# A change to a kernel

A Trainium2 kernel in raw Bass. Each change is traced through the code before it is run; then its result is given, and at the end why.

## The inputs

From the reference program:

~~~python
D_MODEL = 1024
BATCH = 1
SEQ = 256
DEPTH = 1
GRID_W = 64
CTX_LEN = 256
MIX_WIDTH = D_MODEL
POOL_WIDTH = MIX_WIDTH // 2
N_POOL_GROUPS = 4
POOL_GROUP_DIM = POOL_WIDTH // N_POOL_GROUPS
POOL_WINDOWS = (2, 4, 8, 16)
ATTN_WIDTH = MIX_WIDTH - POOL_WIDTH
N_HEADS = 8
HEAD_DIM = ATTN_WIDTH // N_HEADS
NA_KH = 8
NA_KW = 16
NA_QB = 16
NA_KB = 32
NA_NCB = GRID_W // NA_QB
D_FF = 4 * D_MODEL
N_MOD = 6
EPS = 1e-6
CHUNK = 64
A_HEADS = D_MODEL // 128
A_HEAD_DIM = 64
A_LEFT_CHUNKS = 8
A_BAND = A_LEFT_CHUNKS + 1
A_MAX_REL = 128
B_HEADS = D_MODEL // 128
B_Q_LORA = D_MODEL // 4
B_KV_LORA = D_MODEL // 8
B_NOPE = 64
B_ROPE = 32
B_V_DIM = 64
B_QK_DIM = B_NOPE + B_ROPE
ROPE_THETA = 10000.0
Q_BLOCK = 128
A_WIDTH = A_HEADS * A_HEAD_DIM
B_WIDTH = B_HEADS * B_V_DIM
D_MIX = A_WIDTH + B_WIDTH
IN_COLS = 3 * A_WIDTH + B_Q_LORA + B_KV_LORA + B_ROPE
D_FF_2 = ((8 * D_MODEL // 3 + 127) // 128) * 128
NEG_INF = -1e30
_drawn_inputs = setup_inputs
def setup_inputs(seed=0):
    out = dict(first_inputs(seed))
    for name, value in second_inputs(seed + 1).items():
        if name != "x":
            out[name + "_2"] = value
    return out
def setup_inputs(seed=0):
    import zlib
    import numpy as np
    out = dict(_drawn_inputs(seed))
    spreads = {}
    factors = {'rpb': 8.0,
     'ffn1_norm_2': 2.842,
     'mix_norm_2': 4.282,
     'a_q_norm_2': 8.0,
     'a_k_norm_2': 8.0,
     'b_q_lat_norm_2': 8.0,
     'b_kv_lat_norm_2': 6.834,
     'b_q_nope_norm_2': 8.0,
     'b_q_rope_norm_2': 8.0,
     'b_k_nope_norm_2': 8.0,
     'b_k_rope_norm_2': 8.0,
     'ffn2_norm_2': 2.886}
    for name, (base, spread) in spreads.items():
        noise = np.random.default_rng([zlib.crc32(name.encode()), seed]).standard_normal(out[name].shape)
        drawn = base * np.exp(spread * noise) if base else spread * noise
        out[name] = __import__('jax').numpy.asarray(drawn.astype(out[name].dtype))
    for name, factor in factors.items():
        out[name] = (out[name] * factor).astype(out[name].dtype)
    return out
~~~

## The kernel

This version passes the check below. Parts that the changes do not touch are left out, as marked.

~~~python
from contextlib import ExitStack
import numpy as np
import concourse.bass as bass
from concourse import mybir
F32 = mybir.dt.float32
F32R = mybir.dt.float32r
ALU = mybir.AluOpType
ACT = mybir.ActivationFunctionType
AX_X = mybir.AxisListType.X
P = 128
D = 1024
KT = D // P
L = 256
# ... lines 14 to 22 left out
for _name, _n in [("ident", 128), ("cc", 16), ("b_sh1", 8), ("b_sc1", 8), ("b_sh2", 8), ("b_sc2", 8),
                  ("g_mix", 8), ("g_mlp", 8), ("pool_scale", 4), ("g_ffn1", 8), ("g_mix2", 8), ("g_ffn2", 8),
                  ("g_aq", 1), ("g_ak", 1), ("g_bq", 1), ("g_bk", 1), ("g_ql", 2), ("g_kvl", 1),
                  ("invd", 16), ("pool_w", 512), ("mask", 512), ("g_qr", 32), ("g_kr", 32), ("cos2", 64),
# ... lines 27 to 30 left out
EARLY = COLS["pool_w"][0]
# ... lines 32 to 94 left out
    def do(self, fn, *after):
        self.n += 1
        self.items.append((fn, after, True))
        return (self.sem, self.n)
# ... lines 99 to 104 left out
        for fn, after, counts in self.items:
# ... lines 106 to 112 left out
def build(nc, t):
    ctx = ExitStack()
    with ctx:
# ... lines 116 to 124 left out
        Th = sb("Th", [P, KT, 512], F32R)
        Tl = sb("Tl", [P, KT, 512], F32R)
        G1 = sb("G1", [P, D])
        G2 = sb("G2", [P, D])
# ... lines 129 to 131 left out
        PT = [sb(f"PT{i}", [P, 4, L]) for i in range(2)]
        big = sb("big", [P, 11776])
        st = sb("st", [P, 1152])
        ones = sb("ones", [P, P])
        ps = [ctx.enter_context(nc.psum_tensor(f"ps{i}", [P, 512], F32)) for i in range(8)]
        pe, act, dve, pool, sp = (Queue(sem("s_" + n)) for n in ("pe", "act", "dve", "pool", "sp"))
        s_raw = [sem(f"s_raw{i}") for i in range(RAW)]
        def col(name, a=0, b=None):
            at, n = COLS[name]
            return cols[:, at + a:at + (n if b is None else b)]
        ident = col("ident")
# ... lines 143 to 145 left out
        def stat(n):
            a = stat_at[0]
            stat_at[0] += n
            assert stat_at[0] <= 1152
            return st[:, a:a + n]
        def load(name, dst, src, *after):
            s = sem("s_" + name)
            sp.go(lambda e: e.dma_start(dst, src).then_inc(s, 16), *after)
            return (s, 16)
        d_cols = load("cols", cols[:, 0:EARLY], t["cols"][:, 0:EARLY])
        plan = stream_plan()
        freed = {}
        H = [n for n, c in enumerate(plan) if c[3] == "H"]
        used, ready = {}, {}
        state = {"h": 0, "m": 0, "split": 0, "owed": [], "acc": None}
        extra = {}
        def side(n, *load):
            extra.setdefault(n, []).append(load)
# ... lines 164 to 182 stand in the diff
                            landed(n), state["acc"])
            state["acc"] = tk
            acc_done[q] = tk
            freed[n] = tk
        def split(h):
            n = H[h]
            while state["m"] < len(M) and M[state["m"]] < n:
                sum_mod()
            w, s, r = plan[n][2], h % RING, raw[n % RAW]
            t_hi = act.do(lambda e: e.activation(hi[s][:, 0:w], r[:, 0:w], ACT.Copy), landed(n), used.get(h - RING))
            t_lo = dve.do(lambda e: e.tensor_tensor(lo[s][:, 0:w], r[:, 0:w], hi[s][:, 0:w], ALU.subtract), t_hi)
            ready[h] = t_lo
            freed[n] = t_lo
        def refill(most=None):
            owed = state["owed"]
            while owed and most != 0:
                h = owed.pop(0)
                if h < len(H):
                    split(h)
                    most = most and most - 1
        def feed(body, *after, most=None):
            refill(most)
            h = state["h"]
            state["h"] += 1
            while h not in ready:
                refill(1)
            return last_part(h, body, *after)
        def part(h, body, *after, by_k=None):
            a, b = hi[h % RING], lo[h % RING]
            if by_k is None:
                return pe.do(lambda e: body(e, a, b), ready[h], *after)
            for k in range(KT - 1):
                pe.go(lambda e, k=k: body(e, a, b, k), ready[h], *by_k[k])
            return pe.do(lambda e: body(e, a, b, KT - 1), *by_k[KT - 1])
        def last_part(h, body, *after, **how):
            used[h] = part(h, body, *after, **how)
# ... lines 219 to 224 left out
        free = [None] * 8
        def wstat(bank, c0, c1):
            def body(e, a, b):
                for k in range(KT):
                    m = wstat_k(bank, c0, c1)(e, a, b, k)
                return m
            return body
        def wstat_k(bank, c0, c1, at=0):
            def body(e, a, b, k):
                w1, w2 = a[:, k * P:(k + 1) * P], b[:, k * P:(k + 1) * P]
                o = ps[bank][:, at:at + c1 - c0]
                e.matmul(o, w1, Th[:, k, c0:c1], start=(k == 0), stop=False)
                e.matmul(o, w1, Tl[:, k, c0:c1], start=False, stop=False)
                return e.matmul(o, w2, Th[:, k, c0:c1], start=False, stop=(k == KT - 1))
            return body
        def tstat(banks, lhs, n_w, first, last):
            def body(e, a, b):
                for i, tiles in enumerate(lhs):
                    for j, (lh, ll) in enumerate(tiles):
                        nb = len(banks[j])
                        at = [i * nb * n_w + n * n_w for n in range(nb)]
                        f, z = first and i == 0, last and i == len(lhs) - 1
                        for n in range(nb):
                            e.matmul(ps[banks[j][n]][:, 0:n_w], lh, a[:, at[n]:at[n] + n_w], start=f, stop=False)
                        for n in range(nb):
                            e.matmul(ps[banks[j][n]][:, 0:n_w], lh, b[:, at[n]:at[n] + n_w], start=False, stop=False)
                        for n in range(nb):
                            m = e.matmul(ps[banks[j][n]][:, 0:n_w], ll, a[:, at[n]:at[n] + n_w],
                                         start=False, stop=z)
                return m
            return body
        def xt(k, off, i):
            return (Th[:, k, off + i * P:off + (i + 1) * P], Tl[:, k, off + i * P:off + (i + 1) * P])
        half = stat(8)
        t_half = pool.do(lambda e: e.memset(half, -0.5))
        t_ones = dve.do(lambda e: e.memset(ones[:, :], 1.0))
# ... lines 261 to 263 left out
        def square_sum(src, n, scale, dst, *after):
# ... lines 265 to 267 left out
            tk = act.do(lambda e: e.activation(j, src, ACT.Square, scale=scale, accum_out=dst), junk_free[i], *after)
            junk_free[i] = tk
            return tk
        idle = stat(1)
        def load_table(fn):
            act.do(lambda e: e.activation(idle, half[:, 0:1], fn), t_half, act.last())
        def rsqrt(dst, src, n, *after):
            return pool.do(lambda e: e.tensor_tensor(dst, src, half[:, 0:n], ALU.pow), t_half, *after)
        silu_c = stat(16)
        t_silu = act.do(lambda e: e.activation(silu_c, col("cc"), ACT.Silu), d_cols)
        ch, cl = sb("ch", [P, 16], F32R), sb("cl", [P, 16], F32R)
        t_ch = act.do(lambda e: e.activation(ch[:, :], silu_c, ACT.Copy), t_silu)
        t_cl = dve.do(lambda e: e.tensor_tensor(cl[:, :], silu_c, ch[:, :], ALU.subtract), t_ch)
        def mod_row_products(n):
            hf, k = n // KT, n % KT
            def whole(e, w):
                for m in range(2):
                    i = e.matmul(ps[2 * hf + m][0:2, :], silu_c[:, 2 * k:2 * k + 2], w[:, m * 512:(m + 1) * 512],
                                 start=(k == 0), stop=(k == KT - 1))
                return i
            def body(e, a, b):
                ck = slice(2 * k, 2 * k + 2)
                for w, u, f, z in ((a, ch, k == 0, False), (b, ch, False, False), (a, cl, False, k == KT - 1)):
                    for m in range(2):
                        i = e.matmul(ps[2 * hf + m][0:2, :], u[:, ck], w[:, m * 512:(m + 1) * 512], start=f, stop=z)
                return i
            if n in WHOLE:
                freed[n] = pe.do(lambda e: whole(e, raw[n % RAW]), landed(n), t_silu)
                return freed[n]
            return feed(body, t_cl, most=None if state["h"] < N_SPLIT - RING + 1 else 0)
# ... lines 298 to 300 left out
        ss1, v1, r1 = stat(8), stat(4), stat(4)
        srcs = [x[:, 0, :], x[:, 1, :], cx[:, 0, :], cx[:, 1, :]]
        dsts = [xn[:, 0, :], xn[:, 1, :], cx[:, 0, :], cx[:, 1, :]]
        xT = big[:, 6272:10368].rearrange("p (k w) -> p k w", k=KT)
        t_xn = []
        def first_norm(i):
# ... lines 307 to 312 left out
            def finish():
                t_xn.append(dve.do(lambda e: e.tensor_scalar(dsts[i], srcs[i], r1[:, i:i + 1], None, ALU.mult), tk))
# ... lines 315 to 326 left out
        def turn_rows(c, k, b):
            def body(e):
                for j in range(2):
                    for i in range(2):
                        m = e.transpose(ps[b][:, (2 * j + i) * P:(2 * j + i + 1) * P],
                                        dsts[2 * c + i][:, (k + j) * P:(k + j + 1) * P], ident)
                return m
            tk = pe.do(body, d_cols, *t_xn[2 * c:2 * c + 2], free[b])
            turned1.append(tk)
            dst = xT[:, k:k + 2, c * L:(c + 1) * L]
            src = ps[b][:, :].rearrange("p (j w) -> p j w", j=2)
            if k % 4 == 0:
                tk = act.do(lambda e: e.activation(dst, src, ACT.Copy), tk)
            else:
                tk = dve.do(lambda e: e.tensor_copy(dst, src), tk)
            free[b] = tk
            t_xT[(c, k)] = t_xT[(c, k + 1)] = tk
        modr = big[0:2, 0:2048]
        modc, A1, sc1b = stat(16), stat(16), stat(8)
        t_sc1b = dve.do(lambda e: e.tensor_scalar(sc1b, col("b_sc1"), 1.0, None, ALU.add), d_cols)
# ... lines 347 to 350 left out
        def rows_out(hf, tk):
            b, o = 2 * hf, modr[:, 1024 * hf:1024 * hf + 1024]
            free[b] = act.do(lambda e: e.activation(o[:, 0:512], ps[b][0:2, :], ACT.Copy), tk)
            free[b + 1] = dve.do(lambda e: e.tensor_copy(o[:, 512:1024], ps[b + 1][0:2, :]), tk)
            return free[b], free[b + 1]
        def rows_turned(hf, waits):
            def body(e):
                for j in range(KT):
                    m = e.transpose(ps[2 * hf][:, 2 * j:2 * j + 2],
                                    modr[:, 1024 * hf + j * P:1024 * hf + (j + 1) * P], ident[0:2, 0:2])
                return m
            return pe.do(body, *waits)
        for n in range(16):
            t_row = mod_row_products(n)
            if n == 14:
                refill(1)
            if n in (1, 2):
                finish[n - 1]()
            if n == KT - 1:
                t_sh = rows_out(0, t_row)
            if 5 <= n < 9:
                turn_rows(0, 2 * (n - 5), 4 + (n - 5) % 4)
            if 9 <= n < 13:
                turn_rows(1, 2 * (n - 9), 4 + (n - 9) % 4)
            if n == 11:
                tk = rows_turned(0, t_sh)
                free[0] = dve.do(lambda e: e.tensor_tensor(pairs(modc), pairs(ps[0][:, 0:16]), twice(col("b_sh1")),
                                                           ALU.add), tk)
# ... lines 379 to 385 stand in the diff
        sc_free = [None] * 3
        t_T1 = {}
        def modulated(c, *ks):
            late = []
            def subtract(k, sl, f, *after):
                sc_free[k % 3] = dve.do(lambda e: e.tensor_tensor(Tl[:, k, sl], f, Th[:, k, sl], ALU.subtract), *after)
                t_T1[(c, k)] = sc_free[k % 3]
            for k in ks:
                f, j = sc[k % 3][:, 0:L], 2 * k + c
                src, sl = xT[:, k, c * L:(c + 1) * L], slice(c * L, (c + 1) * L)
                th = act.do(lambda e, k=k, j=j, src=src, sl=sl: e.activation(
                    Th[:, k, sl], src, ACT.Identity, bias=modc[:, j:j + 1], scale=A1[:, j:j + 1]), t_mod, t_xT[(c, k)])
                tf = dve.do(lambda e, f=f, j=j, src=src: e.tensor_scalar(
                    f, src, A1[:, j:j + 1], modc[:, j:j + 1], ALU.mult, ALU.add), t_mod, t_xT[(c, k)], sc_free[k % 3])
                late.append((k, sl, f, th, tf))
                if len(late) > 1:
                    subtract(*late.pop(0))
            subtract(*late.pop())
        modulated(0, 0, 1, 2, 3)
        refill(1)
# ... lines 406 to 408 left out
        d_late = (s_late, 16)
        UP = 8 + L + 8
        uT = big[:, 2048:2048 + 4 * UP].rearrange("p (g w) -> p g w", g=4)
        qT = big[:, 3200:4224].rearrange("p (a b) -> p a b", a=4)
        kT = big[:, 4224:6272].rearrange("p (a b) -> p a b", a=4)
        V = big[:, 6272:8320].rearrange("p (a b) -> p a b", a=4)
        t_uz = pool.do(lambda e: e.memset(big[:, 2048:2048 + 4 * UP], 0.0))
        t_u, t_q, t_k = [], [], []
        rot = [0]
        def take(group):
            rot[0] += 1
            return group[rot[0] % len(group)]
        ALL = list(range(8))
        ROT = [4, 5, 6, 7]
        for g in range(4):
            b = take(ALL)
            if g == 0:
                tk = feed_by_k(wstat_k(b, 0, L), [[t_T1[(0, k)], free[b]] for k in range(KT)])
                modulated(1, g)
            else:
                tk = feed(wstat(b, 0, L), free[b], most=2)
# ... lines 430 to 444 stand in the diff
                    tk2 = dve.do(lambda e, n=n, sl=sl: e.tensor_tensor(g[:, sl], ps[bb[n]][:, :], g[:, sl], ALU.add),
                                 tk, t_b)
                    free[bb[n]] = tk2
                    tk2 = dve.do(lambda e, sl=sl: e.tensor_tensor(g[:, sl], g[:, sl], gp[:, sl], ALU.mult), tk2, t_g)
# ... lines 449 to 465 stand in the diff
        side(H[N_SPLIT + 16], "g1", G1[:, :], row[0:1, :].partition_broadcast(P), s_g1)
        side(H[N_SPLIT + 16], "gp", gp[:, :], row[1:2, :].partition_broadcast(P), s_gp)
        for a in range(4):
            b = take(ALL)
            tk = feed(wstat(b, 0, L), free[b], most=2)
            modulated(1, 4 + a)
            free[b] = act.do(lambda e, b=b, a=a: e.activation(qT[:, a, :], ps[b][:, 0:L], ACT.Copy, scale=0.125), tk)
            t_q.append(free[b])
        t_T = t_T1[(1, KT - 1)]
        t_pw = pool.do(lambda e: e.memset(big[:, 8320:8320 + 4 * UP], 0.0), t_T)
        pw = [big[:, 8320 + i * UP:8320 + (i + 1) * UP] for i in range(4)]
        dT = big[:, 9408:10432].rearrange("p (g w) -> p g w", g=4)
        inv = big[:, 10432:11456].rearrange("p (g w) -> p g w", g=4)
        s_inv = sem("s_inv")
        side(H[N_SPLIT + 11], "inv", big[:, 10432:11456], t["invcnt"].partition_broadcast(P), s_inv)
        side(H[N_SPLIT + 15], "bias1", arena[:, 0:4096], t["bias1"], s_b1, t_turn1)
        side(H[N_SPLIT + 20], "g2", G2[:, :], row[2:3, :].partition_broadcast(P), s_g2)
        t_pool = []
        def window(g):
# ... lines 485 to 493 left out
            tk = dve.do(lambda e: e.tensor_tensor(dT[:, g, :], prev[:, 8:8 + L], inv[:, g, :], ALU.mult),
                        tk, (s_inv, 16))
            t_pw = dve.do(lambda e: e.tensor_tensor(dT[:, g, :], dT[:, g, :], uT[:, g, 8:8 + L], ALU.subtract), tk)
            t_pool.append(t_pw)
        for a in range(4):
            b = take(ALL)
            tk = feed(wstat(b, 0, 512), t_T, free[b])
            free[b] = act.do(lambda e, b=b, a=a: e.activation(kT[:, a, :], ps[b][:, :], ACT.Copy), tk)
            t_k.append(free[b])
            window(a)
# ... lines 504 to 530 stand in the diff
        def attention(n_heads, tiles, s_mm, s_after, bias, b_after, scale, v_of, v_after, out_k, bufs, bufs_free,
                      fill):
            items = [(h, i) for h in range(n_heads) for i in range(2)]
            live = {}
            turned = {}
            done = []
            bufs_free = list(bufs_free)
            def scores(h, i):
                b = take(SB)
                n = tiles[i]
                s = (2 * h + i) % len(bufs)
                u = bufs[s][:, 0:n]
                tk = pe.do(lambda e: s_mm(e, ps[b], h, i, n), free[b], *s_after(h))
                m, r, ri = stat(1), stat(1), stat(1)
                tk = dve.do(lambda e: e.tensor_tensor_reduce(
                    out=u, in0=ps[b][:, 0:n], in1=bias(h, i, n), scale=-scale(h), scalar=3e38,
                    op0=ALU.add, op1=ALU.min, accum_out=m), tk, bufs_free[s], *b_after(h))
                free[b] = tk
                tk = act.do(lambda e: e.activation(u, u, ACT.Exp, bias=m, scale=-1.0, accum_out=r), tk)
                live[(h, i)] = (s, u, r, ri, tk)
            def normed(h, i):
                s, u, r, ri, tk = live.pop((h, i))
                tk = dve.do(lambda e: e.reciprocal(ri, r), tk)
                live[(h, i)] = (s, u, dve.do(lambda e: e.tensor_scalar(u, u, ri, None, ALU.mult), tk))
            def turn(h, i):
                s, u, tk = live.pop((h, i))
                b = take(TB)
                n = tiles[i] // P
                def body(e):
                    for c in range(n):
                        m = e.transpose(ps[b][:, c * P:(c + 1) * P], u[:, c * P:(c + 1) * P], ident)
                    return m
                tk = pe.do(body, tk, free[b])
                bufs_free[s] = tk
                sc_free[:] = [tk] * 3
                dst = PT[h % 2][:, 0:n, i * P:(i + 1) * P]
                src = ps[b][:, 0:n * P].rearrange("p (c q) -> p c q", c=n)
                if (2 * h + i) % 3 == 2:
                    tk = dve.do(lambda e: e.tensor_copy(dst, src), tk, pt_read[h % 2], *junk_free)
                else:
                    tk = act.do(lambda e: e.activation(dst, src, ACT.Copy), tk, pt_read[h % 2])
                free[b] = tk
                turned[(h, i)] = tk
            def values(h):
                if h % 2 == 0:
                    done.append(take(OB))
# ... lines 577 to 579 left out
                def body(e):
                    for c in range(nk):
                        q0 = 0 if c * P < tiles[0] else P
                        m = e.matmul(ps[b][r0:r0 + 64, q0:L], v_of(h, c), PT[h % 2][:, c, q0:L], start=(c == 0),
                                     stop=(c == nk - 1), skip_group_check=True)
                    return m
                tk = pe.do(body, turned[(h, 0)], turned[(h, 1)], free[b], *v_after(h))
                pt_read[h % 2] = tk
                if h % 2 == 1:
                    k = out_k + h // 2
                    tk = act.do(lambda e: e.activation(Th[:, k, L:], ps[b][:, 0:L], ACT.Copy), tk)
                    free[b] = dve.do(lambda e: e.tensor_tensor(Tl[:, k, L:], ps[b][:, 0:L], Th[:, k, L:],
                                                               ALU.subtract), tk)
# ... lines 593 to 595 left out
            for n in range(len(items) + LAG + 1):
# ... lines 597 to 606 left out
                for thunk in fill.get(n, ()):
# ... lines 608 to 617 left out
        ACC = [[0, 1], [2, 3]]
        def out_project(k, tiles, body_of, *after):
            h = out_h0[0] + k
            banks = [free[b] for i in tiles for b in ACC[i]] if k == 0 else []
            body = tstat([ACC[i] for i in tiles], [[xt(k, L, i) for i in tiles]], 512, k == 0, k == 7)
            return body_of(h, body, *after, *banks)
        out_h0 = [0]
        def whole(k, *after):
            refill()
            if k == 0:
                out_h0[0] = state["h"]
            state["h"] += 1
            return out_project(k, [0, 1], last_part, *after)
        def first_tile(k, *after):
            refill()
            state["h"] += 1
# ... lines 634 to 656 stand in the diff
            s, v, r = stat(2), stat(1), stat(1)
            for n in range(2):
                tk = square_sum(parts[n], 512, 1 / 32, s[:, n:n + 1], after[n])
            tk = dve.do(lambda e: e.tensor_scalar(v, s[:, 0:1], s[:, 1:2], EPS, ALU.add, ALU.add), tk)
            return r, rsqrt(r, v, 1, tk)
        def add_normed(g, t_g):
            def add(i, after):
                s, v, r = stat(2), stat(1), stat(1)
                b0, b1 = ACC[i]
                t0 = square_sum(ps[b0][:, :], 512, 1 / 32, s[:, 0:1], after)
                t1 = dve.do(lambda e: e.tensor_tensor(sc[1][:, :], ps[b1][:, :], g[:, 512:1024], ALU.mult), after, t_g,
                            sc_free[1])
                free[b1] = square_sum(ps[b1][:, :], 512, 1 / 32, s[:, 1:2], t1)
                free[b0] = dve.do(lambda e: e.tensor_tensor(sc[0][:, :], ps[b0][:, :], g[:, 0:512], ALU.mult), t0, t_g,
# ... lines 671 to 674 left out
                for n, ready_n in enumerate((free[b0], t1)):
                    sl = slice(n * 512, (n + 1) * 512)
                    sc_free[n] = dve.do(lambda e, n=n, sl=sl: e.scalar_tensor_tensor(
                        out=x[:, i, sl], in0=sc[n][:, :], scalar=r, in1=x[:, i, sl], op0=ALU.mult, op1=ALU.add),
# ... lines 679 to 681 left out
        def add_scaled(c):
            def add(i, after):
                for n in range(2):
                    b, sl = ACC[i][n], slice(n * 512, (n + 1) * 512)
                    free[b] = dve.do(lambda e, b=b, sl=sl: e.scalar_tensor_tensor(
                        out=x[:, i, sl], in0=ps[b][:, :], scalar=c, in1=x[:, i, sl], op0=ALU.mult, op1=ALU.add),
# ... lines 688 to 691 left out
        def add_and_norm(i, add, after, *xn_free):
# ... lines 693 to 695 left out
            t0 = dve.do(lambda e: e.tensor_scalar(xn[:, i, 0:512], x[:, i, 0:512], r, None, ALU.mult), tr, *xn_free)
            t1 = act.do(lambda e: e.activation(xn[:, i, 512:1024], x[:, i, 512:1024], ACT.Copy, scale=r), tr, *xn_free)
# ... lines 698 to 705 left out
        def turn_tile(i, t_n, banks, gain, shift):
            out, late = [], []
            cols_i = slice(i * P, (i + 1) * P)
            def subtract(k, f, *after):
                f4_free[k % 4] = dve.do(lambda e: e.tensor_tensor(Tl[:, k, cols_i], f, Th[:, k, cols_i],
                                                                  ALU.subtract), *after)
                return f4_free[k % 4]
            for k in range(KT):
                b = take(banks)
                src = ps[b][:, 0:P]
                tk = pe.do(lambda e, k=k, src=src: e.transpose(src, xn[:, i, k * P:(k + 1) * P], ident),
                           t_n[k // 4], free[b])
                t_turned[i] = tk
                if shift is None:
                    th = act.do(lambda e, k=k, src=src: e.activation(Th[:, k, cols_i], src, ACT.Copy,
                                                                     scale=gain[:, k:k + 1]), tk)
                    tk = dve.do(lambda e, k=k, src=src: e.scalar_tensor_tensor(
                        out=Tl[:, k, cols_i], in0=src, scalar=gain[:, k:k + 1], in1=Th[:, k, cols_i],
                        op0=ALU.mult, op1=ALU.subtract), th)
                    free[b] = tk
                else:
                    f, j = sc[2][:, (k % 4) * P:(k % 4 + 1) * P], k % 4
                    th = act.do(lambda e, k=k, src=src: e.activation(
                        Th[:, k, cols_i], src, ACT.Identity, bias=shift[:, k:k + 1], scale=gain[:, k:k + 1]), tk)
                    free[b] = dve.do(lambda e, k=k, src=src, f=f: e.tensor_scalar(
                        f, src, gain[:, k:k + 1], shift[:, k:k + 1], ALU.mult, ALU.add), th, sc_free[2], f4_free[j])
# ... lines 732 to 734 left out
                    tk = subtract(*late.pop(0))
                out.append(tk)
            if late:
                out.append(subtract(*late.pop()))
# ... lines 739 to 741 left out
        def boundary(first, second, add, gain, shift, ahead, n_w, *after):
# ... lines 743 to 748 left out
            t_n = run(rest, lambda: refill(1))
            rest = add_and_norm(1, add, tk, *after)
            next(rest)
            ta = turn_tile(0, t_n, [0, 1] + [b for b in ROT if b not in ahead], gain, shift)
            refill(1)
            t_n = run(rest, lambda: refill(1))
            h0 = state["h"]
            state["h"] += 4
            while h0 + 3 not in ready:
                refill(1)
            refill()
# ... lines 760 to 763 left out
            tb = turn_tile(1, t_n, [0, 1, 2, 3], gain, shift)
# ... lines 765 to 767 left out
        t_T = boundary([lambda: first_tile(7, t_attn1)], [lambda k=k: second_tile(k) for k in range(4, 8)],
                       add_normed(G1, t_G1), A2, sh2, [4, 5], 512, t_A2, t_sh2, t_attn1)
# ... lines 770 to 772 left out
        def hidden_parts(f, tk):
            i, j = f % 4, f % 8
            th = act.do(lambda e: e.activation(Th[:, j, L:], fbuf[i], ACT.Copy), tk, down_done.get(f - 8))
            tl = dve.do(lambda e: e.tensor_tensor(Tl[:, j, L:], fbuf[i], Th[:, j, L:], ALU.subtract), th)
# ... lines 777 to 782 left out
        def tail(n):
            refill()
# ... lines 785 to 791 left out
        def hidden_rows(made, n):
            for g in range(n // 2):
                def body(e, g=g):
                    for f in range(2):
                        for i in range(2):
                            m = e.transpose(ps[6 + g][:, f * L + i * P:f * L + (i + 1) * P],
                                            rows_of(PT[0], i)[:, (2 * g + f) * P:(2 * g + f + 1) * P], ident)
                    return m
                tk = pe.do(body, *made, free[6 + g])
                f_free[:] = [tk] * 4
                dst = slice(2 * g, 2 * g + 2)
                src = ps[6 + g][:, :].rearrange("p (f w) -> p f w", f=2)
                tk = act.do(lambda e, dst=dst, src=src: e.activation(Th[:, dst, L:], src, ACT.Copy), tk)
                free[6 + g] = dve.do(lambda e, dst=dst, src=src: e.tensor_tensor(Tl[:, dst, L:], src, Th[:, dst, L:],
                                                                                 ALU.subtract), tk)
# ... lines 807 to 813 left out
        for i in range(2):
            r, f = rows_of(PT[1], i), rows_of(PT[0], i)
            free[4 + i] = act.do(lambda e, i=i, r=r: e.activation(r, ps[4 + i][:, :], ACT.Relu), t_T[i], *junk_free)
            made.append(dve.do(lambda e, r=r, f=f: e.tensor_tensor(f, r, r, ALU.mult), free[4 + i], *pt_read))
        r_free[:] = made[1:] * 4
        for what, f in mlp_order(FM, MLP_LAG):
            if what == "up" and f >= 4:
                i = f % 4
                b = 4 if f == 4 else take(ROT)
                tk = feed(wstat(b, 0, L), free[b], most=2)
                if f == 4:
                    hidden_rows(made, 4)
                if f == 8:
                    load_table(ACT.Silu)
                free[b] = act.do(lambda e, b=b, i=i: e.activation(rbuf[i], ps[b][:, 0:L], ACT.Relu), tk, r_free[i])
                tk = dve.do(lambda e, i=i: e.tensor_tensor(fbuf[i], rbuf[i], rbuf[i], ALU.mult), free[b], f_free[i])
                r_free[i] = tk
                hid[f] = hidden_parts(f, tk)
            elif what == "up":
                pass
            elif f < FM - TAIL:
                down(f, hid[f])
# ... lines 836 to 842 stand in the diff
        t_T = boundary(*tail(FM), add_normed(G2, t_G2), col("g_ffn1"), None, [4, 5], 512)
        def swiglu(t_T):
            down_done.clear()
            hid.clear()
            made = []
            for i in range(2):
                r, f = rows_of(PT[1], i)[:, 0:L], rows_of(PT[0], i)[:, 0:L]
                tk = act.do(lambda e, i=i, r=r: e.activation(r, ps[4 + i][:, 0:L], ACT.Silu), t_T[i], *junk_free)
                free[4 + i] = dve.do(lambda e, i=i, r=r, f=f: e.tensor_tensor(f, r, ps[4 + i][:, L:], ALU.mult), tk,
                                     *f_free, *pt_read)
                made.append(free[4 + i])
            r_free[:] = made[1:] * 4
            for what, f in mlp_order(F2, FFN_LAG):
                if what == "up" and f >= 2:
                    i = f % 4
                    bg, bu = (4, 5) if f == 2 else (take(ROT), take(ROT))
# ... lines 859 to 865 left out
                    free[bu] = dve.do(lambda e, b=bu, i=i: e.tensor_tensor(fbuf[i], rbuf[i], ps[b][:, 0:L], ALU.mult),
# ... lines 867 to 876 left out
        t_l = boundary(*swiglu(t_T), add_scaled(0.5), col("g_mix2"), None, LB, 416)
# ... lines 878 to 881 left out
        qTa = big[:, 0:1024].rearrange("p (a b) -> p a b", a=4)
        kTa = big[:, 1024:2048].rearrange("p (a b) -> p a b", a=4)
        Va = big[:, 2048:3072].rearrange("p (a b) -> p a b", a=2)
        qTb = big[:, 3072:5120].rearrange("p (a b) -> p a b", a=8)
        kTb = big[:, 5120:7168].rearrange("p (a b) -> p a b", a=8)
        Vb = big[:, 7168:8192].rearrange("p (a b) -> p a b", a=2)
        qf = big[:, 8192:9728].rearrange("p (t h d) -> p t h d", t=2, h=8)
        kf = big[:, 9728:11264].rearrange("p (t h d) -> p t h d", t=2, h=8)
        ropet = big[:, 11264:11520].rearrange("p (t h d) -> p t h d", t=1, h=8)[:, 0]
        rab = [stat(256).rearrange("p (h d) -> p h d", h=8), stat(256).rearrange("p (h d) -> p h d", h=8)]
        qn = [G2[:, 0:512], G2[:, 512:1024]]
        qn_free = [t_x_last, t_x_last]
        sq = [G1[:, 0:512], G1[:, 512:1024]]
# ... lines 895 to 902 left out
        def inv_rms(src, n, d, *after):
            v, r = stat(n), stat(n)
            tk = dve.do(lambda e: e.tensor_scalar(v, src, 1.0 / d, EPS, ALU.mult, ALU.add), *after)
            return r, rsqrt(r, v, n, tk)
        cq, sq_t, ck, sk = (big[:, 11520 + 64 * i:11520 + 64 * (i + 1)].rearrange("p (t d) -> p t d", t=2)
                            for i in range(4))
        t_rot = []
        for dst, tab, g in ((cq, "cos2", "g_qr"), (sq_t, "sin2", "g_qr"), (ck, "cos2", "g_kr"), (sk, "sin2", "g_kr")):
            t_rot.append(dve.do(lambda e, dst=dst, tab=tab, g=g: e.tensor_tensor(
                dst, col(tab).rearrange("p (t d) -> p t d", t=2), col(g).unsqueeze(1).broadcast_to([P, 2, 32]),
                ALU.mult), t_attn1, d_late))
        t_rot = t_rot[-1]
        gq8 = stat(1)
        t_gq8 = dve.do(lambda e: e.tensor_scalar(gq8, col("g_aq"), 0.125, None, ALU.mult))
        def by_row(banks, n_w):
            out = []
            for j in range(4):
                lhs = [[xt(2 * j + i, 0, 0), xt(2 * j + i, 0, 1)] for i in range(2)]
                body = tstat([[b] for b in banks], lhs, n_w, j == 0, j == 3)
                out.append(lambda body=body, j=j: feed(body, *([free[b] for b in banks] if j == 0 else [])))
# ... lines 923 to 927 left out
        krn = stat(64)
        t_lat, t_L = [], []
        def latents_a(tk):
            s, v, r = stat(6), stat(6), stat(6)
# ... lines 932 to 939 left out
            tq = dve.do(lambda e: e.tensor_tensor(v, s, col("invd", 0, 6), ALU.mult), tq)
            tq = dve.do(lambda e: e.tensor_scalar(v, v, EPS, None, ALU.add), tq)
            return r, rsqrt(r, v, 6, tq)
        def latents_b(r, tq):
            for i in range(2):
                for n, (c0, c1, dst) in enumerate(((0, 256, qln[i][:, 0:256]), (256, 384, qln[i][:, 256:384]),
                                                   (384, 416, krn[:, 32 * i:32 * i + 32]))):
                    tn = dve.do(lambda e, i=i, n=n, c0=c0, c1=c1, dst=dst: e.tensor_scalar(
                        dst, ps[LB[i]][:, c0:c1], r[:, 3 * i + n:3 * i + n + 1], None, ALU.mult), tq, *junk_free)
                free[LB[i]] = tn
                t_lat.append(tn)
        def latents_turn():
            for c, g in ((0, col("g_ql", 0, 1)), (1, col("g_ql", 1, 2)), (2, col("g_kvl"))):
                def body(e, c=c):
                    for i in range(2):
                        m = e.transpose(ps[c][:, i * P:(i + 1) * P], qln[i][:, c * P:(c + 1) * P], ident)
                    return m
                tt = pe.do(body, *t_lat, free[c])
                junk_free[0] = junk_free[1] = tt
                tt = act.do(lambda e, c=c, g=g: e.activation(Th[:, c, L:], ps[c][:, 0:L], ACT.Copy, scale=g), tt)
                free[c] = dve.do(lambda e, c=c, g=g: e.scalar_tensor_tensor(
                    out=Tl[:, c, L:], in0=ps[c][:, 0:L], scalar=g, in1=Th[:, c, L:], op0=ALU.mult,
                    op1=ALU.subtract), tt)
                t_L.append(free[c])
        def qk_a(banks, tk):
            out = []
            for i in range(2):
                j, o, tq = squares(ps[banks[i]][:, :].rearrange("p (h d) -> p h d", h=8), (8, 64), tk)
                s = stat(8)
# ... lines 969 to 972 left out
        def qk_b(banks, scales):
            out = []
            for i, (r, tq) in enumerate(scales):
                b = banks[i]
                free[b] = dve.do(lambda e, i=i, b=b, r=r: e.tensor_tensor(
                    qn[i].rearrange("p (h d) -> p h d", h=8), ps[b][:, :].rearrange("p (h d) -> p h d", h=8),
                    r.unsqueeze(2).broadcast_to([P, 8, 64]), ALU.mult), tq, qn_free[i])
                out.append(free[b])
            return out
        def qk_turn(banks, tns, dstT, g, t_g):
            out = []
            for i in range(2):
                b = banks[i]
                def body(e, i=i, b=b):
                    for a in range(4):
                        m = e.transpose(ps[b][:, a * P:(a + 1) * P], qn[i][:, a * P:(a + 1) * P], ident)
                    return m
                tt = pe.do(body, tns[i], free[b])
                qn_free[i] = tt
                free[b] = act.do(lambda e, i=i, b=b: e.activation(
                    dstT[:, :, i * P:(i + 1) * P], ps[b][:, :].rearrange("p (a q) -> p a q", a=4), ACT.Copy,
                    scale=g), tt, t_g, t_attn1)
# ... lines 995 to 999 left out
        def rotate(i, src, cos, sin, heads, dst, *after):
            a, b = (u[:, 0:heads, :] for u in rab)
            ta = pool.do(lambda e: e.tensor_tensor(a, src, cos[:, i, :].unsqueeze(1).broadcast_to([P, heads, 32]),
                                                  ALU.mult), *after, rope_free[0], t_rot)
            tb = pool.do(lambda e: e.tensor_tensor(b, src, sin[:, i, :].unsqueeze(1).broadcast_to([P, heads, 32]),
                                                  ALU.mult), ta)
# ... lines 1006 to 1008 left out
            t1 = pool.do(lambda e: e.tensor_tensor(dst[:, :, 64:80], wide(a, 0), wide(b, 16), ALU.subtract), tb)
            rope_free[0] = pool.do(lambda e: e.tensor_tensor(dst[:, :, 80:96], wide(b, 0), wide(a, 16), ALU.add), t1)
            return rope_free[0]
        def q_heads_a(i, n, tk):
            src = ps[FB[i][n]][:, 0:384].rearrange("p (h d) -> p h d", h=4)
            j, o, tq = squares(src, (4, 96), tk)
            s, v, r = stat(8), stat(8), stat(8)
# ... lines 1016 to 1018 left out
            dve.do(lambda e: e.tensor_scalar(v[:, 0:4], s[:, 0:4], 1 / 64, EPS, ALU.mult, ALU.add), ta)
            tq = dve.do(lambda e: e.tensor_scalar(v[:, 4:8], s[:, 4:8], 1 / 32, EPS, ALU.mult, ALU.add), tq)
            scale_of["q", i, n] = (r, rsqrt(r, v, 8, tq))
        def q_heads_b(i, n):
# ... lines 1023 to 1025 left out
            t_qf[i].append(dve.do(lambda e: e.tensor_tensor(
                qf[:, i, 4 * n:4 * n + 4, 0:64], src[:, :, 0:64], r[:, 0:4].unsqueeze(2).broadcast_to([P, 4, 64]),
                ALU.mult), tq))
            free[b] = dve.do(lambda e: e.tensor_tensor(
                ropet[:, 4 * n:4 * n + 4, :], src[:, :, 64:96], r[:, 4:8].unsqueeze(2).broadcast_to([P, 4, 32]),
                ALU.mult), tq, rope_free[0])
# ... lines 1032 to 1037 left out
        def k_heads_a(i, n):
# ... lines 1039 to 1041 left out
            free[b] = act.do(lambda e: e.activation(
                Vb[:, i, n * 256:(n + 1) * 256].rearrange("p (h d) -> p h d", h=4), src[:, :, 64:128], ACT.Copy),
# ... lines 1044 to 1046 left out
        def k_heads_b(i, n):
            j, o, tq = scale_of["k", i, n]
            s = stat(4)
# ... lines 1050 to 1052 left out
        def k_heads_c(i, n):
# ... lines 1054 to 1056 left out
            free[b] = dve.do(lambda e: e.tensor_tensor(
                kf[:, i, 4 * n:4 * n + 4, 0:64], src[:, :, 0:64], r.unsqueeze(2).broadcast_to([P, 4, 64]),
                ALU.mult), tq, free[b])
            t_kf[i].append(free[b])
        t_qb, t_kb = [], []
        def turn_heads(src, dst, g, tin, tout, i, n):
            b = FB[i][n]
            def body(e):
                for h in range(4):
                    m = e.transpose(ps[b][0:96, h * P:(h + 1) * P], src[:, i, 4 * n + h, :], ident)
                return m
            tt = pe.do(body, *tin[i], free[b])
            o = dst[0:96, 4 * n:4 * n + 4, i * P:(i + 1) * P]
            v = ps[b][0:96, :].rearrange("p (h q) -> p h q", h=4)
            gc = cols[0:96, COLS[g][0]:COLS[g][0] + 1]
            free[b] = act.do(lambda e: e.activation(o, v, ACT.Copy, scale=gc), tt)
# ... lines 1073 to 1079 left out
        tk = q4[3]()
# ... lines 1081 to 1089 left out
        tk = k4[3]()
        load_table(ACT.Exp)
# ... lines 1092 to 1102 left out
        t_ka = qk_turn(KB, tns, kTa, col("g_ak"), None)
# ... lines 1104 to 1108 left out
        tk = v4[3]()
        t_va = []
        for i, b in enumerate(VB):
            free[b] = act.do(lambda e, b=b, i=i: e.activation(Va[:, i, :], ps[b][:, :], ACT.Copy), tk)
            t_va.append(free[b])
        refill()
# ... lines 1115 to 1123 left out
        mask = col("mask").rearrange("p (t w) -> p t w", t=2)
        fill = {}
        def at_step(n, fn, *args):
            fill.setdefault(n, []).append(lambda out: fn(*args))
# ... lines 1128 to 1136 left out
        at_step(32, load_table, ACT.Silu)
        for n, k in ((17, 0), (19, 1), (21, 2), (23, 3)):
            at_step(n, whole, k)
        for n, k in ((26, 4), (29, 5), (33, 6)):
            fill[n] = [lambda out, k=k: first_tile(k, out[k])]
        bufs2 = [sc[n % 3][:, L * (n // 3):L * (n // 3 + 1)] for n in range(6)]
        heads2 = attention(
            16, (128, 256), lambda e, o, h, i, n: sA(e, o, h, i, n) if h < 8 else sB(e, o, h - 8, i, n),
            lambda h: (*t_qa, *t_ka) if h < 8 else (*t_qb, *t_kb),
            lambda h, i, n: biasA(h, i, n) if h < 8 else mask[:, i, 0:n], lambda h: [(s_bA, 16) if h < 8 else d_late],
            lambda h: 1.0 if h < 8 else float(96 ** -0.5),
            lambda h, c: (Va if h < 8 else Vb)[:, c, (h % 8) * 64:(h % 8 + 1) * 64],
            lambda h: t_va if h < 8 else t_vb, 0, bufs2, sc_free * 2, fill)
# ... lines 1150 to 1171 left out
        for n, (name, j, w, kind) in enumerate(plan):
            for item in extra.get(n, ()):
                dst, src, s = item[1], item[2], item[3]
                sp.go(lambda e, dst=dst, src=src, s=s: e.dma_start(dst, src).then_inc(s, 16), *item[4:])
            sp.go(lambda e, n=n, name=name, j=j, w=w: e.dma_start(raw[n % RAW][:, 0:w], t[name][j, :, :])
                  .then_inc(s_raw[n % RAW], 16), freed.get(n - RAW))
        for i, sl, tk in extra["end"]:
# ... lines 1179 to 1291 left out
~~~

## The check

Each version is built for the chip and then run in the instruction-level simulator with its race detector on. The run must end, and the outputs must be finite and agree with the reference within bounds. A version can fail by a data race, a semaphore race, a deadlock, NaN or inf, wrong values, a read of memory that it has not written, or a refusal by the build. The simulator fills memory that was never written with NaN and refuses most reads of bytes that still belong to an earlier tile.

## Change 1, to the kernel above

~~~diff
--- before.py
+++ after.py
@@ -164,19 +164,19 @@
         def landed(n):
             return (s_raw[n % RAW], 16 * (n // RAW + 1))
         M = [n for n, c in enumerate(plan) if c[3] == "M"]
-        acc = [big[:, 0:1024], big[:, 1024:2048]]
-        acc_read = {}
+        acc = [big[:, 0:1024], big[:, 1024:2048], big[:, 10432:11456], big[:, 0:1024]]
+        acc_free = {}
         acc_done = {}
         def sum_mod():
             m = state["m"]
             state["m"] += 1
             n, q, k = M[m], m // 8, m % 8
-            a = acc[q % 2]
+            a = acc[q]
             r = raw[n % RAW]
             s_k = silu_c[:, 2 * k:2 * k + 1]
             if k == 0:
                 tk = dve.do(lambda e: e.tensor_scalar(a, r[:, :], s_k, None, ALU.mult), landed(n), t_silu,
-                            acc_read[q - 2])
+                            acc_free[q])
             else:
                 tk = dve.do(lambda e: e.scalar_tensor_tensor(out=a, in0=r[:, :], scalar=s_k, in1=a,
                                                              op0=ALU.mult, op1=ALU.add),
@@ -379,7 +379,7 @@
                 t_modc = free[0]
         t_turn1 = turned1[-1]
         t_modT = rows_turned(1, rows_out(1, t_row))
-        acc_read[-2] = acc_read[-1] = t_modT
+        acc_free[0] = acc_free[1] = t_modT
         free[2] = dve.do(lambda e: e.tensor_tensor(pairs(A1), pairs(ps[2][:, 0:16]), twice(sc1b), ALU.add), t_modT,
                          t_sc1b)
         t_mod = dve.do(lambda e: e.tensor_tensor(pairs(A1), pairs(A1), twice(col("g_mix")), ALU.mult), free[2], t_modc)
@@ -430,15 +430,15 @@
                 modulated(1, g)
             free[b] = act.do(lambda e, b=b, g=g: e.activation(uT[:, g, 8:8 + L], ps[b][:, 0:L], ACT.Copy), tk, t_uz)
             t_u.append(free[b])
-        def mod_row(q, g, t_b, t_g):
-            bb = [take([6, 7]), take([6, 7])]
+        def mod_row(q, g, t_b, t_g, bb):
             def body(e):
                 for n in range(2):
-                    m = e.matmul(ps[bb[n]][:, :], ones[:, :], acc[q % 2][:, n * 512:(n + 1) * 512], start=True,
+                    m = e.matmul(ps[bb[n]][:, :], ones[:, :], acc[q][:, n * 512:(n + 1) * 512], start=True,
                                  stop=True)
                 return m
             tk = pe.do(body, acc_done[q], t_ones, free[bb[0]], free[bb[1]])
-            acc_read[q] = tk
+            if q == 0:
+                acc_free[3] = tk
             def finish():
                 for n in range(2):
                     sl = slice(n * 512, (n + 1) * 512)
@@ -449,17 +449,26 @@
                 mod_rows[q] = tk2
             return finish
         mod_rows = {}
-        def mod_col(q, dst):
-            b = take(ROT)
+        def mod_row_sum(q, bb):
+            def body(e):
+                for n in range(2):
+                    m = e.matmul(ps[bb[n]][0:1, :], ones[:, 0:1], acc[q][:, n * 512:(n + 1) * 512], start=True,
+                                 stop=True)
+                return m
+            tk = pe.do(body, acc_done[q], t_ones, free[bb[0]], free[bb[1]])
+            o = acc[q][0:1, :]
+            free[bb[0]] = act.do(lambda e: e.activation(o[:, 0:512], ps[bb[0]][0:1, :], ACT.Copy), tk)
+            free[bb[1]] = dve.do(lambda e: e.tensor_copy(o[:, 512:1024], ps[bb[1]][0:1, :]), tk)
+            row_done[q] = free[bb[0]], free[bb[1]]
+        def mod_col(q, dst, b):
             def body(e):
                 for j in range(8):
-                    m = e.matmul(ps[b][:, j:j + 1], acc[q % 2][:, j * P:(j + 1) * P], ones[:, 0:1], start=True,
-                                 stop=True)
+                    m = e.transpose(ps[b][:, j:j + 1], acc[q][0:1, j * P:(j + 1) * P], ident[0:1, 0:1])
                 return m
-            tk = pe.do(body, acc_done[q], t_ones, free[b])
-            acc_read[q] = tk
+            tk = pe.do(body, *row_done[q], free[b])
             free[b] = dve.do(lambda e: e.tensor_tensor(dst, ps[b][:, 0:8], bias_of[q], ALU.add), tk)
-            return free[b]
+            col_done[q] = free[b]
+        row_done, col_done = {}, {}
         bias_of = {1: col("b_sh2"), 2: col("b_sc2")}
         s_g1, s_g2, s_gp = sem("s_g1"), sem("s_g2"), sem("s_gp")
         row = t["rows"]
@@ -504,27 +513,28 @@
         sh2 = stat(8)
         vb = [0, 1, 2, 3]
         def pool_product(g):
-            b = take([6, 7])
-            tk = pe.do(lambda e: e.matmul(ps[b][:, 0:L], col("pool_w", g * P, (g + 1) * P), dT[:, g, :],
-                                          start=True, stop=True), t_pool[g], d_late, free[b])
+            o = ps[6 + g % 2][:, g // 2 * L:(g // 2 + 1) * L]
+            return o, pe.do(lambda e: e.matmul(o, col("pool_w", g * P, (g + 1) * P), dT[:, g, :], start=True, stop=True),
+                            t_pool[g], d_late, free[6 + g % 2])
+        def pool_out(g, o, tk):
             gain = col("pool_scale", g, g + 1)
-            tk = act.do(lambda e: e.activation(Th[:, g, L:], ps[b][:, 0:L], ACT.Copy, scale=gain), tk, t_xused)
-            free[b] = dve.do(lambda e: e.scalar_tensor_tensor(out=Tl[:, g, L:], in0=ps[b][:, 0:L], scalar=gain,
-                                                              in1=Th[:, g, L:], op0=ALU.mult, op1=ALU.subtract), tk)
+            tk = act.do(lambda e: e.activation(Th[:, g, L:], o, ACT.Copy, scale=gain), tk, t_xused,
+                        free[6 + g % 2])
+            free[6 + g % 2] = dve.do(lambda e: e.scalar_tensor_tensor(out=Tl[:, g, L:], in0=o, scalar=gain, in1=Th[:, g, L:],
+                                                           op0=ALU.mult, op1=ALU.subtract), tk)
         for j in range(4):
             lhs = [[xt(2 * j + i, 0, 0), xt(2 * j + i, 0, 1), xt(2 * j + i, L, 0), xt(2 * j + i, L, 1)]
                    for i in range(2)]
+            if j == 3:
+                pools = [pool_product(g) for g in range(4)]
             tk = feed(tstat([[b] for b in vb], lhs, 512, j == 0, j == 3), *[free[b] for b in vb])
         t_xused = tk
+        load_table(ACT.Exp)
         t_v = []
-        for g in range(4):
-            pool_product(g)
         for i, b in enumerate(vb):
             free[b] = act.do(lambda e, b=b, i=i: e.activation(V[:, i, :], ps[b][:, :], ACT.Copy), tk)
             t_v.append(free[b])
-        refill()
-        load_table(ACT.Exp)
-        finish_G1 = mod_row(0, G1, (s_g1, 16), (s_gp, 16))
+        acc_free[2] = t_pool[3]
         SB, TB, OB = [4, 5], [6], [7]
         pt_read = [None, None]
         LAG = 3
@@ -634,23 +644,31 @@
             return out_project(k, [0], part, *after)
         def second_tile(k):
             return out_project(k, [1], last_part)
-        fill = {n: [lambda out, k=k: whole(k)] for n, k in ((2, 0), (4, 1), (6, 2), (8, 3))}
+        fill = {n: [lambda out, k=k: whole(k)] for n, k in ((3, 0), (5, 1), (7, 2), (9, 3))}
         fill[11] = [lambda out: first_tile(4, out[0])]
         fill[14] = [lambda out: first_tile(5, out[1])]
         fill[18] = [lambda out: first_tile(6, out[2])]
         for n in range(24):
             n < 16 or fill.setdefault(n - 10, []).append(lambda out: state["m"] < 24 and sum_mod())
         bufs1 = [s[:, :] for s in sc] + [big[:, 8320 + 512 * n:8320 + 512 * (n + 1)] for n in range(2)]
-        fill[1] = [lambda out: finish_G1()]
+        def start_G1(out):
+            for g in range(4):
+                pool_out(g, *pools[g])
+            finish_G1.append(mod_row(0, G1, (s_g1, 16), (s_gp, 16), [0, 1]))
+        finish_G1 = []
+        sc2, A2 = stat(8), stat(8)
+        fill[0] = [start_G1]
+        fill[1] = [lambda out: finish_G1[0]()]
+        fill.setdefault(16, []).append(lambda out: mod_row_sum(1, SB))
+        fill.setdefault(17, []).append(lambda out: mod_row_sum(2, SB))
+        fill[18] += [lambda out: mod_col(1, sh2, 4), lambda out: mod_col(2, sc2, 4)]
         heads1 = attention(8, (512, 512), s1, lambda h: (t_q[h // 2], t_k[h // 2]),
                            bias1, lambda h: [(s_b1, 16), t_zero], lambda h: 1.0,
                            lambda h, c: V[:, c, h * 64:(h + 1) * 64], lambda h: t_v, 4, bufs1, sc_free + t_pool[3:] * 2, fill)
         t_attn1 = heads1[-1]
         t_G1 = mod_rows[0]
         side(H[N_SPLIT + 26], "gp2", gp[:, :], row[3:4, :].partition_broadcast(P), s_gp, mod_rows[0])
-        sc2, A2 = stat(8), stat(8)
-        t_sh2 = mod_col(1, sh2)
-        t_sc2 = mod_col(2, sc2)
+        t_sh2, t_sc2 = col_done[1], col_done[2]
         t_A2 = dve.do(lambda e: e.scalar_tensor_tensor(out=A2, in0=sc2, scalar=1.0, in1=col("g_mlp"), op0=ALU.add,
                                                        op1=ALU.mult), t_sc2)
         def row_scale(parts, after):
@@ -836,7 +854,7 @@
                 if f == 24:
                     refill()
                     assert state["m"] == 32
-                    mod_row(3, G2, (s_g2, 16), (s_gp, 32))()
+                    mod_row(3, G2, (s_g2, 16), (s_gp, 32), [6, 7])()
                     t_G2 = mod_rows[3]
         junk_free[0] = junk_free[1] = r_free[3]
         side(next(n for n, c in enumerate(plan) if c[0] == "ffn1_gate") + 8, "gp3", gp[:, :], t["rows"][4:5, :].partition_broadcast(P), s_gp, t_G2)
~~~

### Trace

1. Hunks in order.
 - `acc` becomes four views of `big`: 0:1024, 1024:2048, 10432:11456, and 0:1024 again. `acc_read` becomes `acc_free`.
 - `acc_free[0]` and `acc_free[1]` are set from `t_modT`.
 - `mod_row` takes its banks as an argument and sets `acc_free[3]` only for q = 0.
 - New `mod_row_sum` writes row 0 of two banks and copies it into `acc[q][0:1]`. `mod_col` now transposes that row.
 - `pool_product` is split from `pool_out`. Products go to halves of banks 6 and 7 before the fourth V feed. `refill()` is dropped, the Exp load is earlier, and `acc_free[2] = t_pool[3]`.
 - The fill table moves `whole` to 3, 5, 7, 9, adds `start_G1` at 0, row sums at 16 and 17, and columns at 18.
 - `mod_row(3, ...)` names banks 6, 7.

2. Is each key of `acc_free` set when `sum_mod` reads it at k = 0? Keys 0 and 1 replace old keys -2 and -1 at the same line. For q = 2 (m = 16) the old code needed `acc_read[0]`, set by `mod_row(0)` after a `refill()` that is now gone. The new key is set just before that place, with no more splits traced beforehand. For q = 3 (m = 24) the old key came from `mod_col(1)` after attention; the new one comes at fill 0. Both keys exist in time.

3. Does `acc[2]` overwrite live bytes? `inv` is exactly 10432:11456, read by the vector multiply in each `window(g)`. The last window ends in `t_pool[3]`, a later tick of the same queue, and it depends on that multiply. The inv DMA is awaited by `(s_inv, 16)` before the read. `dT` ends at 10432, and `bufs1` covers 8320:9344. No printed range in attention meets it.

4. `acc[3]` shares 0:1024 with `acc[0]`. The only late reader of `acc[0]` is `mod_row(0)` on PE, whose tick is `acc_free[3]`, awaited at m = 24. It then lives until f = 24 of the MLP. The printed MLP buffers lie in `PT`; `qTa` takes 0:1024 only later. Any use in the left-out lines cannot be judged.

5. Pool products: g = 0 gives bank 6 columns 0:256, g = 1 bank 7 0:256, g = 2 bank 6 256:512, g = 3 bank 7 256:512. Each is a complete group (`start=True, stop=True`). The Trainium skill says a starting matmul clears bits over the bank but not data, so g = 0's result survives g = 2. Could ScalarE read bank 6 for g = 0 while PE still writes g = 2? `pools[0]`'s tick alone would permit it. But the read also waits for `t_xused`, the V feed issued after all four products; the skill states that matmuls complete in program order. Closed.

6. Within `pool_out`, g = 0 reads by ScalarE, then VectorE after that tick; `free[6]` becomes the VectorE tick. g = 2 waits for `free[6]` before ScalarE reads bank 6 again. Bank 7 follows the same chain for g = 1 and 3. First writes of TB = 6 and OB = 7 wait for `free[6]` and `free[7]`. The loop body is partly left out, but a `turn` needs the exp and normalise of a previous item, behind LAG = 3, so it is traced after fill 0.

7. Who orders `whole(0)` after the Th and Tl halves, since its `after` is empty? `out_project` with k = 0 waits for `free[0..3]`. `finish_G1[0]()` at fill 1 set `free[0]` and `free[1]` to VectorE adds traced after all four `pool_out` subtracts. Each subtract waited for the ScalarE write of Th. `whole(0)` is at fill 3, hence covered; k = 1..3 follow on PE.

8. `mod_row(0)` on banks 0, 1: `free[0]` and `free[1]` are the V copies on ScalarE, so the broadcast sum cannot overwrite V's sums. `G1` and `gp` arrive by side loads at `H[N_SPLIT + 16]`. After 16 feeds from N_SPLIT, the final feed's own refill has split up to about N_SPLIT + 14 + RING, so dropping `refill()` does not hold back those DMAs for any ring of two or more.

9. Can moving `whole` by one step deadlock `sum_mod`? Fill 6 (m = 16) now has splits up to N+16+RING, where it had N+17+RING; fill 8 (m = 18) has N+17 where it had N+18. From fill 9 the counts match, and fill 10 (m = 20) works with N+18 as before. That demands item H[N+19+RING] lie above M[20] − RAW. M[16] lies at least four items before M[20], and H[N+17+RING] is only two streamed splits earlier, plus any M items between them, which themselves bring M[16] nearer. The requirement is likely still met for an ordinary RAW. The plan itself is left out.

10. Are `acc_done[1]` and `acc_done[2]` final at fills 16 and 17? The loop puts eight sums at fills 6 to 13, starting from index 16 by its `n < 16 or` form. Splits only add earlier ones. m reaches 24 by fill 13 if it starts at 16. The start count depends on the left-out plan; a complete q = 1 by then is what the loop's numbering says. `fill[1]`, `fill[0]` and `fill[18] +=` overwrite none of the sums.

11. Row sum arithmetic: stationary `ones[:, 0:1]`, moving 512 columns, output [1, 512] in one bank: sum over partitions. Both copies wait for the second matmul, so PE has read all of `acc[q]` before row 0 is overwritten. Copies read bank 4 on ScalarE and bank 5 on VectorE, never one bank together. `mod_col` waits for both, transposes [1,128] to [128,1] with a 1×1 identity, the same form as `rows_turned`, and fills columns 0..7. Values equal the old product up to rounding.

12. Bank 4 at fill 18: the first column waits for `free[4]`, VectorE reads 0:8, and the second waits for that. The next users of banks 4 and 5, after attention, use the updated entries. Banks chosen by a shifted `rot` are still guarded by `free`. Attention has 16 items and loop range 20, so step 18 runs. `col_done` exists before use, and `sc2`, `A2` are the same 16 stat columns moved.

13. Exp loaded before the Copy activations: the skill says Copy is in every set. `mod_row(3, ..., [6, 7])` names both banks and waits on both; `hidden_rows` users update `free` too.

14. No fault found. The riskiest new access is ScalarE's read of bank 6 beside the product of g = 2; `t_xused` closes it. What remains is left-out plan placement and hidden users of `big`. The forecast is a pass.

Verdict before the run: it passes the check (chance of passing: 82 in 100).

### Result

The version passed the check.

## Why change 1 passed

A near version failed with a data race:

~~~text
PsumBankConflict: PSUM bank conflict (core 0): DVE READ(ps6) and the earlier Activation READ(ps6) both use PSUM bank 6, partitions 0-31, and nothing orders them: the earlier instruction is Activation instruction #85 and engine DVE is only synchronized with Activation instructions through #84.
Prior Instruction I-817 : ACT Activation out=[dt.float32r@Th_set+768:[[4096, 128], [1, 256]]] in=[dt.float32@ps6_set+256:[[512, 128], [1, 256]], 0, dt.float32@cols_set+193:[[1459, 128], [1, 1]], 0] func=ActivationFunctionType.Copy  update:S[s_act]++1
[cut]
~~~

From that version to this one:

~~~diff
--- before.py
+++ after.py
@@ -514,11 +514,12 @@
         vb = [0, 1, 2, 3]
         def pool_product(g):
-            o = ps[6 + g // 2][:, g % 2 * L:(g % 2 + 1) * L]
+            o = ps[6 + g % 2][:, g // 2 * L:(g // 2 + 1) * L]
             return o, pe.do(lambda e: e.matmul(o, col("pool_w", g * P, (g + 1) * P), dT[:, g, :], start=True, stop=True),
-                            t_pool[g], d_late, free[6 + g // 2])
+                            t_pool[g], d_late, free[6 + g % 2])
         def pool_out(g, o, tk):
             gain = col("pool_scale", g, g + 1)
-            tk = act.do(lambda e: e.activation(Th[:, g, L:], o, ACT.Copy, scale=gain), tk, t_xused)
-            return dve.do(lambda e: e.scalar_tensor_tensor(out=Tl[:, g, L:], in0=o, scalar=gain, in1=Th[:, g, L:],
+            tk = act.do(lambda e: e.activation(Th[:, g, L:], o, ACT.Copy, scale=gain), tk, t_xused,
+                        free[6 + g % 2])
+            free[6 + g % 2] = dve.do(lambda e: e.scalar_tensor_tensor(out=Tl[:, g, L:], in0=o, scalar=gain, in1=Th[:, g, L:],
                                                            op0=ALU.mult, op1=ALU.subtract), tk)
         for j in range(4):
@@ -653,5 +654,5 @@
         def start_G1(out):
             for g in range(4):
-                free[6 + g // 2] = pool_out(g, *pools[g])
+                pool_out(g, *pools[g])
             finish_G1.append(mod_row(0, G1, (s_g1, 16), (s_gp, 16), [0, 1]))
         finish_G1 = []
~~~

The easiest place to break is the sharing of banks 6 and 7 by the four pool products. Each bank holds two results in its halves, and each half is read first by ScalarE, then by VectorE. The PSUM page states that two engines on one bank and quadrant collide even when both only read and their columns differ.

In this version g = 0 and g = 2 share bank 6. `pool_out` makes the ScalarE copy wait for `free[6 + g % 2]`, and the VectorE subtract stores its own tick there. The copy of g = 2 therefore waits for the subtract of g = 0, and bank 7 follows the same chain for g = 1 and g = 3.

The near version put g = 0 and g = 1 in bank 6 through `6 + g // 2`, and its copy waited only for `tk, t_xused`. Its message names an Activation read of `ps6_set+256`, which is the g = 1 half, written to `Th_set+768`, against an unordered DVE read of ps6. That DVE read is the subtract of g = 0: `start_G1` queues the copies one after another, so the copy of g = 0 is Activation #84, the last one DVE had waited for, and the copy of g = 1 is #85. The partner's operands are cut from the message.

The trace in hindsight. The forecast was right. Step 6 decided it: it follows `free[6]` from the subtract of g = 0 to the copy of g = 2. Step 5 closes the overlap of copies with PE writes through `t_xused`, a risk apart from the near version's.

Step 14's "`t_xused` closes it" speaks of the product of g = 2 and holds; it does not cover the pair of readers, which step 6 does. 

Steps 4, 8, 9 and 10 rested on left-out lines: the uses of `big`, the stream plan, RING and RAW, and the count at which `sum_mod` starts. Step 6 also leaned on the partly omitted attention loop. The pass settles these doubts for the simulator's run of this plan; the chip was not run.

To carry over. When two results are packed into one PSUM bank and quadrant and two engines read each in turn, check that the first engine's read of the second result and the other engine's read of the first are ordered, one way or the other, even where columns differ and all accesses are reads.
